# A change to a kernel

A Trainium2 kernel in raw Bass. Each change is traced through the code before it is run; then its result is given, and at the end why.

## The inputs

From the reference program:

~~~python
D_MODEL = 1024
BATCH = 1
SEQ = 256
DEPTH = 2
N_MIXERS = 4
D_FF = 2816
N_MOD = 9
EPS = 1e-6
Q_BLOCK = 128
GRID_W = 64
POOL_WINDOWS = (2, 4, 8, 16)
N_POOL = len(POOL_WINDOWS)
POOL_GROUP = D_MODEL // N_POOL
DIFF_HEADS = 8
DIFF_HEAD_DIM = D_MODEL // DIFF_HEADS // 2
DIFF_V_DIM = 2 * DIFF_HEAD_DIM
ROPE_THETA = 500000.0
ROT_DIM = DIFF_HEAD_DIM // 4
GQA_HEADS = 8
GQA_KV_HEADS = 2
GQA_HEAD_DIM = D_MODEL // GQA_HEADS
GQA_GROUP = GQA_HEADS // GQA_KV_HEADS
GQA_Q_DIM = GQA_HEADS * GQA_HEAD_DIM
GQA_KV_DIM = GQA_KV_HEADS * GQA_HEAD_DIM
AXIAL_THETA = 10000.0
AXIAL_DIM = GQA_HEAD_DIM // 2
CONV_WIDTH = 3
DEPTH_2 = 1
A_HEADS = 8
A_HEAD_DIM = 64
A_WIDTH = A_HEADS * A_HEAD_DIM
MOBA_BLOCK = 256
MOBA_TOPK = 3
MOBA_QCHUNK = 32
ROPE_THETA_2 = 10000.0
B_HEADS = 4
B_HEAD_DIM = 128
B_WIDTH = B_HEADS * B_HEAD_DIM
MLSTM_CHUNK = 64
CONV_WIDTH_2 = 4
D_FF_2 = ((8 * D_MODEL + 3 * 256 - 1) // (3 * 256)) * 256
NORM_EPS = 1e-6
IN_WIDTH = sum(IN_SIZES)
def setup_inputs(seed=0):
    out = dict(first_inputs(seed))
    for name, value in second_inputs(seed + 1).items():
        if name != "x":
            out[name + "_2"] = value
    return out
def setup_inputs(seed=0):
    import zlib
    import numpy as np
    out = dict(_drawn_inputs(seed))
    spreads = {}
    factors = {'norm_mix_g_2': 5.071,
     'b_igate_2': 200.0,
     'mlstm_norm_g_2': 23.625,
     'norm_ffn_g_2': 11.063,
     'norm_final_g_2': 21.585}
    for name, (base, spread) in spreads.items():
        noise = np.random.default_rng([zlib.crc32(name.encode()), seed]).standard_normal(out[name].shape)
        drawn = base * np.exp(spread * noise) if base else spread * noise
        out[name] = __import__('jax').numpy.asarray(drawn.astype(out[name].dtype))
    for name, factor in factors.items():
        out[name] = (out[name] * factor).astype(out[name].dtype)
    return out
~~~

## The kernel

This version passes the check below. Parts that the changes do not touch are left out, as marked.

~~~python
import math
from collections import namedtuple
from contextlib import ExitStack
import numpy as np
import concourse.bass as bass
from concourse import mybir
F32 = mybir.dt.float32
F32R = mybir.dt.float32r
ALU = mybir.AluOpType
ACT = mybir.ActivationFunctionType
AX = mybir.AxisListType
P = 128
D = 1024
S = 256
TB = S // P
KT = D // P
# ... lines 17 to 19 left out
BLK = 512
# ... lines 21 to 24 left out
NMOD = 9
MCH = 512
A, B, T, M = 4, 5, 6, 7
# ... lines 28 to 36 left out
class Nth:
    def __init__(self, first, i=None, per=0):
        self.first, self.i, self.per = first, i, per
        self.at = first if i is None else i * per + first
    def back(self, k):
        return self.first - k if self.i is None else self.i * self.per + (self.first - k)
    def lap(self, size):
# ... lines 44 to 48 left out
    def next(self, name):
        n = self.n.get(name, 0)
        self.n[name] = n + 1
        if self.i is None:
            return Nth(n)
        return Nth(n, self.i, self.per[name])
    def seen(self, name):
        n = self.n.get(name, 0)
        return n if self.i is None else self.i * self.per[name] + n
# ... lines 58 to 98 left out
def build(nc, d, out):
    ctx = ExitStack()
    def sb(name, cols, dt=F32, parts=P):
        return ctx.enter_context(nc.sbuf_tensor(name, [parts, cols], dt))
    def sem(name):
        return ctx.enter_context(nc.semaphore(name))
    with ctx:
        ps = ctx.enter_context(nc.psum_tensor("ps", [P, 8, BLK], F32))
# ... lines 107 to 116 left out
        arena = sb("arena", 9984)
        ident = sb("ident", P)
        ones = sb("ones", P)
        cols = sb("cols", 104)
        modb = sb("modb", 2 * NMOD * KT)
        modc = sb("modc", 2 * NMOD * KT)
        scol = sb("scol", KT)
# ... lines 124 to 129 stand in the diff
        xnt = xn[:, :].rearrange("p (t n) -> p t n", t=TB)
        nth = nthi[:, :].rearrange("p (k s) -> p k s", k=KT)
        ntl = ntlo[:, :].rearrange("p (k s) -> p k s", k=KT)
        hth = hthi[:, :].rearrange("p (b k s) -> p b k s", b=2, k=2)
        htl = htlo[:, :].rearrange("p (b k s) -> p b k s", b=2, k=2)
        C_NORM, C_C, C_MIX, C_FFN, C_CONV = 0, 48, 56, 64, 72
# ... lines 136 to 142 left out
        class Arena:
            def __init__(self):
                self.at = 0
            def take(self, n, parts=P):
                self.at += n
                assert self.at <= 9984, self.at
                return arena[0:parts, self.at - n:self.at]
# ... lines 150 to 155 stand in the diff
        row = arena[:, 9984 - D:9984]
        ar = Arena()
        ar.at = 4 * MCH * 2 + MCH + TB * FFW
        padded = ar.take(2 * (S + 16)).rearrange("p (k s) -> p k s", k=2)
        win = [ar.take(2 * (S + 16)).rearrange("p (k s) -> p k s", k=2) for _ in range(2)]
# ... lines 161 to 182 left out
        ar.at = rest
# ... lines 184 to 186 left out
        ar.at = rest
# ... lines 188 to 201 left out
        raw_landed = [sem(f"raw_landed{i}") for i in range(RAW)]
        w_hi, w_lo, w_used = sem("w_hi"), sem("w_lo"), sem("w_used")
        filled = {b: sem(f"filled{b}") for b in (A, B, T, M)}
        drained = {b: sem(f"drained{b}") for b in (A, B, T, M)}
        sums_done = sem("sums_done")
        sums_read = [sem("sums_read0"), sem("sums_read1")]
        silu_done = sem("silu_done")
# ... lines 209 to 220 stand in the diff
            sem("row_landed"), sem("edge_landed"), sem("attn_landed"), sem("mix_landed"), sem("late_landed"))
        consts_set, cact_ready = sem("consts_set"), sem("cact_ready")
        out_done, y_ready = sem("out_done"), sem("y_ready")
        dve_chain, pool_chain, act_chain = sem("dve_chain"), sem("pool_chain"), sem("act_chain")
        pool_diff, pool_hi, pool_lo = sem("pool_diff"), sem("pool_hi"), sem("pool_lo")
        lam_prod, lam_exp = sem("lam_prod"), sem("lam_exp")
        roped = sem("roped")
        top_ready, probs_ready, mix_ready, head_out, out_copied = (
            sem("top_ready"), sem("probs_ready"), sem("mix_ready"), sem("head_out"), sem("out_copied"))
        heads_v, heads_rstd, heads_normed = sem("heads_v"), sem("heads_rstd"), sem("heads_normed")
        conv_in, conv_sum, conv_out, conv_done = sem("conv_in"), sem("conv_sum"), sem("conv_out"), sem("conv_done")
        gated = sem("gated")
        mask_landed, attention_over = sem("mask_landed"), sem("attention_over")
        rows_step, rows_act, rows_done = sem("rows_step"), sem("rows_act"), sem("rows_done")
        hb_ready, den_abs = sem("hb_ready"), sem("den_abs")
        den_ready, decay_in, decay_out = sem("den_ready"), sem("decay_in"), sem("decay_out")
        y_done, merged = sem("y_done"), sem("merged")
        def kn(w, k0, k, c0, n):
            return w.rearrange("(k p) n -> p k n", p=P)[:, k0:k0 + k, c0:c0 + n]
        ffns = [(d["ffn_w_gu"][0, 0], d["ffn_w_down"][0, 0]), (d["ffn_w_gu"][0, 1], d["ffn_w_down"][0, 1]),
# ... lines 241 to 248 stand in the diff
        pool_pieces = [(d["pool_w"].rearrange("g (k p) n -> p (g k) n", p=P), 8)]
        qkv_pieces = pieces_of_matrix(d["diff_w_qkv"], range(0, 3 * D, BLK))
        wo_pieces = pieces_of_matrix(d["diff_w_o"], (0, BLK))
# ... lines 252 to 263 left out
        class Chain:
            def __init__(self, eng, s):
                self.eng, self.s, self.n = eng, s, 0
            def link(self, ins):
                ins.then_inc(self.s, 1)
                self.n += 1
            def wait(self):
                self.eng.wait_ge(self.s, self.n)
# ... lines 272 to 274 left out
        def _(sp):
            n = Tally()
            def free_slot(p):
                if p.i is not None or p.first >= RAW:
                    sp.wait_ge(w_hi, p.back(RAW - 2))
                    sp.wait_ge(w_lo, p.back(RAW - 2))
                s = p.first % RAW
                return raw[:, s * PIECE:(s + 1) * PIECE], raw_landed[s]
            def load_gu(w, j, k0):
                dst, landed = free_slot(n.next("piece"))
                dst = dst.rearrange("p (k g n) -> p k g n", k=4, g=2)
                src = w.rearrange("(k p) (g n) -> p k g n", p=P, g=2)
                for g in range(2):
                    sp.dma_start(dst[:, :, g, :], src[:, k0:k0 + 4, g, bass.ds(j * FFW, FFW)]).then_inc(landed, 16)
            def load_down(w, j):
                dst, landed = free_slot(n.next("piece"))
                dst = dst.rearrange("p (k n) -> p k n", k=2)
                src = w.rearrange("(j k p) n -> p k j n", p=P, k=2)
# ... lines 293 to 295 left out
            def ffn(f):
                gu, down = ffns[f]
# ... lines 298 to 306 left out
                load_down(down, STEPS - 1)
            def matrix(pieces):
                for src, k in pieces:
                    dst, landed = free_slot(n.next("piece"))
                    dst = dst.rearrange("p (k n) -> p k n", k=k)
# ... lines 312 to 317 stand in the diff
            sp.dma_start(prow[64:72, :], d["norm_ffn_g_2"].rearrange("a (k p) -> (a k) p", p=P)).then_inc(prm_landed, 16)
            sp.dma_start(prow[72:104, :], d["conv_w_2"].rearrange("a j (k p) -> (a j k) p", p=P)).then_inc(prm_landed, 16)
            for l in range(2):
                sp.dma_start(brow[l], d["mod_b"][l, :].rearrange("(k p) -> k p", p=P)).then_inc(prm_landed, 16)
            sp.dma_start(ident[:, :], d["ident"]).then_inc(ident_landed, 16)
            sp.dma_start(x, d["x"][0].rearrange("(t p) n -> p t n", p=P)).then_inc(x_landed, 16)
# ... lines 324 to 335 left out
            for t in range(TB):
                sp.wait_ge(y_ready, t + 1)
                sp.dma_start(out[0, t * P:(t + 1) * P, :], xnt[:, t, :]).then_inc(out_done, 16)
            sp.wait_ge(out_done, 16 * TB)
        @block.tensor
        def _(pe):
            n = Tally()
            def piece():
                p = n.next("piece")
                pe.wait_ge(w_lo, p.back(-2))
                s = p.first % RING
                return whi[:, s * PIECE:(s + 1) * PIECE], wlo[:, s * PIECE:(s + 1) * PIECE]
            def bank(b):
                f = n.next(b)
                if f.first:
                    pe.wait_ge(drained[b], f.at)
                return ps[:, b, :]
            def three(o, hi, lo, wh, wl, start, stop):
                pe.matmul(o, hi, wh, start=start, stop=False)
                pe.matmul(o, hi, wl, start=False, stop=False)
                return pe.matmul(o, lo, wh, start=False, stop=stop)
            def turned(t, h, first):
                pe.wait_ge(nt_lo, 4 * first + 2 * t + h + 1)
            def columns(kt, first):
                o = [None, None]
                for h in range(kt // 4):
                    wh, wl = piece()
                    wh = wh.rearrange("p (k n) -> p k n", k=4)
                    wl = wl.rearrange("p (k n) -> p k n", k=4)
                    for t in range(TB):
                        if h == 0:
                            o[t] = bank((A, B)[t])
                        if first is not None:
                            turned(t, h, first)
                        for k in range(4):
                            kk = 4 * h + k
                            mm = three(o[t], nth[:, kk, t * P:(t + 1) * P], ntl[:, kk, t * P:(t + 1) * P],
                                       wh[:, k, :], wl[:, k, :], kk == 0, kk == kt - 1)
                        if t == 0 and h == kt // 4 - 1:
                            mm.then_inc(filled[A], 1)
                    mm.then_inc(w_used, 1)
# ... lines 377 to 379 left out
            def down(par, start, stop, s=None):
                wh, wl = piece()
                wh = wh.rearrange("p (k h n) -> p k h n", k=2, h=2)
                wl = wl.rearrange("p (k h n) -> p k h n", k=2, h=2)
                for t in range(TB):
                    if start:
                        sums_free(t, s)
                    for h in range(2):
                        for k in range(2):
                            mm = three(ps[:, 2 * t + h, :], hth[:, par, k, t * P:(t + 1) * P],
                                       htl[:, par, k, t * P:(t + 1) * P], wh[:, k, h, :], wl[:, k, h, :],
                                       start and k == 0, stop and k == 1)
# ... lines 392 to 397 stand in the diff
                o = bank(T)
                for k in range(2):
                    for t in range(TB):
                        mm = pe.transpose(o[:, (2 * k + t) * P:(2 * k + t + 1) * P],
                                          sil[:, t, k * P:(k + 1) * P], ident[:, :])
                mm.then_inc(filled[T], 1)
            def sum_chunk():
                c = n.next("chunk")
                pe.wait_ge(acc_step, c.at * KT + KT)
                o = bank(M)
# ... lines 408 to 413 stand in the diff
                for h, b in enumerate((M, T)):
                    pe.matmul(bank(b), ones[:, :], xn[:, h * BLK:(h + 1) * BLK], start=True, stop=True)\
                      .then_inc(filled[b], 1)
# ... lines 417 to 440 stand in the diff
                step(1, True)
                if MOD_LOOP[f][2][0]:
                    sum_chunk()
                with pe.Fori(0, (STEPS - 3) // 2) as i:
                    n.enter(i, pe_turn(f))
                    for e in range(2):
                        step(e, False)
# ... lines 448 to 454 stand in the diff
                    gate_rows()
# ... lines 456 to 466 stand in the diff
                wl = wl.rearrange("p (k n) -> p k n", k=KT)
                s = n.next("sums").at
                for t in range(TB):
# ... lines 470 to 476 left out
                    if t == 0:
                        mm.then_inc(sums_done, 1)
                mm.then_inc(w_used, 1)
            def onto_sums(halves, first, k0=0):
                s = n.next("sums").at
                for c in range(2):
                    for h in range(halves):
                        wh, wl = piece()
                        wh = wh.rearrange("p (k n) -> p k n", k=4)
                        wl = wl.rearrange("p (k n) -> p k n", k=4)
                        for t in range(TB):
# ... lines 488 to 490 left out
                            for k in range(4):
                                kk = k0 + 4 * h + k
                                mm = three(ps[:, 2 * t + c, :], nth[:, kk, t * P:(t + 1) * P],
                                           ntl[:, kk, t * P:(t + 1) * P], wh[:, k, :], wl[:, k, :],
                                           h == 0 and k == 0, h == halves - 1 and k == 3)
                            if c == 1 and h == halves - 1 and t == 0:
                                mm.then_inc(sums_done, 1)
# ... lines 498 to 504 stand in the diff
                pe.wait_ge(drained[B], n.seen(B))
                def scores(h):
                    o = bank(T)
                    for i, c0 in enumerate((0, D)):
# ... lines 509 to 511 left out
                    mm.then_inc(filled[T], 1)
                    pe.wait_ge(drained[T], n.seen(T))
                    for c, b in enumerate((A, B)):
# ... lines 515 to 519 left out
                        mm.then_inc(filled[b], 1)
                def mix(h):
# ... lines 522 to 527 left out
                    mm.then_inc(filled[M], 1)
# ... lines 529 to 548 left out
            def second_mix():
                first = n.next("turned").at
                pe.wait_ge(mix_landed, 16 * 4)
                o = bank(M)
                for t in range(TB):
                    for k in range(KT):
# ... lines 555 to 561 stand in the diff
                    pe.wait_ge(conv_in, 2 * b + 2)
                    for t in range(TB):
                        o = bank((T, M)[t])
                        for q in range(4):
                            mm = pe.transpose(o[:, q * P:(q + 1) * P], convin[:, t, q * P:(q + 1) * P], ident[:, :])
                        mm.then_inc(filled[(T, M)[t]], 1)
# ... lines 568 to 571 left out
                for r in range(HA // 2):
# ... lines 573 to 577 left out
                    mm.then_inc(filled[T], 1)
                    pe.wait_ge(drained[T], n.seen(T))
                    for e in range(2):
# ... lines 581 to 584 left out
                        pe.matmul(o[:, P:3 * P], qkTa[rows, P:S], qkTa[rows, S:2 * S], start=True, stop=True)\
                          .then_inc(filled[A], 1)
# ... lines 587 to 590 left out
                        mm.then_inc(filled[M], 1)
# ... lines 592 to 614 left out
                for h in range(HB):
# ... lines 616 to 626 left out
                    pe.matmul(o[:, 129:258], scT[:, S:S + P], vbx[:, 1, h, :], start=False, stop=True)\
                      .then_inc(filled[B], 1)
# ... lines 629 to 632 left out
                first = n.next("turned").at
# ... lines 634 to 641 left out
            def for_b(first):
                wh, wl = piece()
                wh = wh.rearrange("p (k n) -> p k n", k=4)
                wl = wl.rearrange("p (k n) -> p k n", k=4)
                for t in range(TB):
# ... lines 647 to 651 left out
                    if t == 0:
                        mm.then_inc(filled[A], 1)
                mm.then_inc(w_used, 1)
            pe.sem_inc(w_used, 1)
            pe.wait_ge(prm_landed, 16 * 7)
            pe.wait_ge(ident_landed, 16)
            o = bank(A)
            pe.transpose(o[:, 0:NROWS], prow[0:NROWS, :], ident[0:NROWS, 0:NROWS])
# ... lines 660 to 667 stand in the diff
            pool()
            turn_join()
            ffn(1, True)
# ... lines 671 to 681 left out
        def _(act):
            n = Tally()
            own = Chain(act, act_chain)
            def make_hi():
                p = n.next("piece")
                act.wait_ge(raw_landed[p.first % RAW], p.lap(RAW) * 32 + 32)
                if p.i is not None or p.first >= RING:
                    act.wait_ge(w_used, p.back(RING - 2))
# ... lines 690 to 692 left out
            def split(k):
                for _ in range(k):
                    make_hi()
            def full(b):
                f = n.next(b)
                act.wait_ge(filled[b], (n.next("small B") if b == B else f).at + 1)
                return ps[:, b, :]
# ... lines 700 to 715 left out
            def step(par, k, ahead=3):
                steps(None, k, ahead)
                inner_hi(par)
# ... lines 719 to 731 left out
            def join(split_too=True, squared=1):
                n.next("join")
                for t in range(TB):
                    for _ in range(squared):
                        squares(t)
                    for h in range(2):
# ... lines 738 to 741 left out
                        if split_too:
                            act.wait_ge(drained[b], f.at + 1)
                            nc.scalar.activation(nth[:, 4 * h:4 * h + 4, t * P:(t + 1) * P],
                                                 xnt[:, t, h * BLK:(h + 1) * BLK].rearrange("p (k s) -> p k s", k=4),
                                                 ACT.Copy).then_inc(nt_hi, 1)
            def turned_hi():
                for t in range(TB):
                    for h in range(2):
                        o = full(((A, B), (T, M))[t][h])
                        nc.scalar.activation(nth[:, 4 * h:4 * h + 4, t * P:(t + 1) * P],
                                             o.rearrange("p (k s) -> p k s", k=4), ACT.Copy).then_inc(nt_hi, 1)
            def skip_chunks(k):
                for _ in range(k):
                    n.next(M)
# ... lines 756 to 770 left out
                    gate_rows(0.5)
            def pool():
                for g in range(4):
                    act.wait_ge(pool_diff, g + 1)
                    src = win[(g + 1) % 2][:, :, 8:8 + S]
                    nc.scalar.activation(nth[:, 2 * g:2 * g + 2, :], src, ACT.Copy).then_inc(pool_hi, 1)
                gate_rows(1.0)
                split(1)
            def diff_attention():
                for b in range(6):
                    split(2)
                    f = n.next(A)
                    act.wait_ge(filled[A], f.at + 1)
# ... lines 784 to 822 left out
            def second_mix():
# ... lines 824 to 874 left out
                act.wait_ge(filled[T], n.seen(T))
                own.link(nc.scalar.activation(va_rows[0], ps[0:4, T, S:2 * S], ACT.Abs))
                own.wait()
                own.link(nc.scalar.activation(va_rows[0], va_rows[0], ACT.Exp, scale=-1.0))
                own.wait()
# ... lines 880 to 902 left out
                for c in range(2):
                    n.next(A)
                    n.next(B)
                    split(1)
# ... lines 907 to 914 stand in the diff
            join()
            ffn(0, True)
            join(False)
# ... lines 918 to 933 left out
        def _(dve):
# ... lines 935 to 944 left out
            def split(k):
                for _ in range(k):
                    make_lo()
            def full(b):
                f = n.next(b)
                dve.wait_ge(filled[b], (n.next("small B") if b == B else f).at + 1)
                return ps[:, b, :]
            def full_with_piece(b, pieces_behind):
                n.next(b)
                dve.wait_ge(w_used, n.seen("piece") - (pieces_behind - 1))
                return ps[:, b, :]
            def add_chunk():
                c = n.next("chunk")
                for k in range(KT):
                    if k % 4 == 0:
                        dve.wait_ge(mod_landed[k // 4], c.at * 16 + 16)
                    src = mraw[k // 4][:, k % 4, :]
                    if k == 0:
                        e = v.tensor_scalar(acc, src, cact[:, 0:1], None, ALU.mult)
                    else:
                        dve.wait_ge(acc_step, c.at * KT + k)
                        e = v.scalar_tensor_tensor(acc, src, cact[:, k:k + 1], acc, ALU.mult, ALU.add)
                    e.then_inc(acc_step, 1)
            def keep_chunk(at):
# ... lines 969 to 974 stand in the diff
                for t, b in enumerate((A, B)):
                    if t == 0:
                        f = n.next(A)
# ... lines 978 to 984 left out
            def inner_lo(par):
                f = n.next(T)
                dve.wait_ge(ht_hi, n.next("inner").at + 1)
                at = slice(par * BLK, (par + 1) * BLK)
                v.tensor_tensor(htlo[:, at], ps[:, T, :], hthi[:, at].bitcast(F32), ALU.subtract)\
# ... lines 990 to 999 stand in the diff
                turns = (STEPS - 1) // 2 - (f == 4)
                with dve.Fori(0, turns) as i:
                    n.enter(i, {"piece": 6, A: 2, B: 2, T: 2, "silu": 4, "inner": 2,
                                **({M: per, "chunk": per} if per else {})})
# ... lines 1004 to 1024 left out
            def joined(t, gated, by_piece):
                s = n.next("sums 0") if t == 0 else n.next("sums 1")
                if t == 0:
                    dve.wait_ge(sums_done, s.at + 1)
                else:
                    dve.wait_ge(w_used, n.seen("piece") - (by_piece - 1))
                o = ps[:, 2 * t:2 * t + 2, :].rearrange("p b n -> p (b n)")
                if gated:
# ... lines 1033 to 1035 left out
                    v.tensor_tensor(xnt[:, t, :], o, gate[:, :], ALU.mult).then_inc(sums_read[t], 1)
# ... lines 1037 to 1039 left out
                else:
                    v.tensor_tensor(x[:, t, :], x[:, t, :], o, ALU.add).then_inc(sums_read[t], 1)
                    dve.wait_ge(sums_read[t], s.at + 1)
            def join(g_cols, shift=None, scale=None, sums=True, gated=True, by_piece=2, split_too=True,
                     final=False):
                if scale is not None:
                    own.link(v.scalar_tensor_tensor(scol[:, :], scale, 1.0, g_cols, ALU.add, ALU.mult))
                    own.wait()
                    g_cols = scol[:, :]
                for t in range(TB):
                    if sums:
                        joined(t, gated, by_piece)
                        if gated:
                            own.wait()
# ... lines 1054 to 1057 left out
                    if final:
                        r, nx = n.next("rstd"), n.next("x")
                        if t == 0:
                            dve.wait_ge(row_landed, 32)
                        dve.wait_ge(rstd_done, r.at + 1)
# ... lines 1063 to 1071 stand in the diff
                        for q in range(4):
                            k = 4 * h + q
                            e = v.tensor_scalar(xnt[:, t, k * P:(k + 1) * P], o[:, q * P:(q + 1) * P],
                                                g_cols[:, k:k + 1], None if shift is None else shift[:, k:k + 1],
                                                ALU.mult, *(() if shift is None else (ALU.add,)))
                        e.then_inc(drained[b], 1)
                    if split_too:
                        for h in range(2):
                            dve.wait_ge(nt_hi, n.next("turned half").at + 1)
                            at = nth[:, 4 * h:4 * h + 4, t * P:(t + 1) * P]
                            v.tensor_tensor(ntl[:, 4 * h:4 * h + 4, t * P:(t + 1) * P],
                                            xnt[:, t, h * BLK:(h + 1) * BLK].rearrange("p (k s) -> p k s", k=4),
                                            at.bitcast(F32), ALU.subtract).then_inc(nt_lo, 1)
            def turned_lo():
                for t in range(TB):
                    for h in range(2):
# ... lines 1088 to 1091 left out
                        dve.wait_ge(nt_hi, n.next("turned half").at + 1)
                        v.tensor_tensor(ntl[:, 4 * h:4 * h + 4, t * P:(t + 1) * P],
                                        ps[:, b, :].rearrange("p (k s) -> p k s", k=4),
                                        nth[:, 4 * h:4 * h + 4, t * P:(t + 1) * P].bitcast(F32), ALU.subtract)\
                         .then_inc(nt_lo, 1)
                        v.engine_nop().then_inc(drained[b], 1)
            def pool():
# ... lines 1099 to 1101 left out
                for g, w in enumerate(WINDOWS):
                    own.wait()
# ... lines 1104 to 1106 left out
                    own.wait()
                    src, lo, hi = padded, 1, S + 16
                    own.link(v.tensor_tensor(win[0][:, :, 1:hi], src[:, :, 0:hi - 1], src[:, :, 1:hi], ALU.add))
                    for j in range(1, g + 1):
                        m = 1 << (j - 1)
                        src, dst = win[(j - 1) % 2], win[j % 2]
                        lo, hi = lo + m, hi - m
                        own.wait()
                        own.link(v.tensor_tensor(dst[:, :, lo:hi], src[:, :, lo - m:hi - m], src[:, :, lo + m:hi + m],
                                                 ALU.add))
                    own.wait()
# ... lines 1118 to 1124 left out
                    own.wait()
                    diff = win[(g + 1) % 2][:, :, 8:8 + S]
                    v.scalar_tensor_tensor(diff, o[:, :, 8:8 + S], 1.0 / w, padded[:, :, 8:8 + S],
                                           ALU.mult, ALU.subtract).then_inc(pool_diff, 1)
                    dve.wait_ge(pool_hi, g + 1)
# ... lines 1130 to 1135 stand in the diff
                dve.wait_ge(drained[M], n.seen(M))
                dve.wait_ge(drained[T], n.seen(T))
                dve.wait_ge(row_landed, 16)
                own.link(v.tensor_tensor(gate[:, :], gate[:, :], row, ALU.mult))
                own.wait()
            def diff_attention():
# ... lines 1142 to 1150 left out
                own.wait()
# ... lines 1152 to 1155 left out
                own.wait()
                own.link(v.tensor_scalar(lam[:, 5:6], lam[:, 4:5], LAM_INIT, None, ALU.subtract))
                own.wait()
# ... lines 1159 to 1195 left out
            def second_mix():
# ... lines 1197 to 1208 left out
                for b in range(2):
# ... lines 1210 to 1220 left out
                    for q in range(4):
# ... lines 1222 to 1228 left out
                        for j in range(4):
                            tap = cols[:, C_CONV + 8 * j + k:C_CONV + 8 * j + k + 1]
                            src = pad[:, j:j + S]
# ... lines 1232 to 1344 left out
                for t in range(TB):
                    s = n.next("sums 0") if t == 0 else n.next("sums 1")
                    if t == 0:
                        dve.wait_ge(sums_done, s.at + 1)
                    else:
                        dve.wait_ge(w_used, n.seen("piece") - 1)
# ... lines 1351 to 1354 left out
                for c in range(2):
# ... lines 1356 to 1364 left out
                    own.wait()
# ... lines 1366 to 1368 left out
                own.wait()
# ... lines 1370 to 1372 left out
                split(4)
            v.engine_nop().then_inc(w_lo, 1)
            o = full(A)
            v.tensor_copy(cols[:, :], o[:, 0:NROWS]).then_inc(cols_copied, 1)
# ... lines 1377 to 1387 stand in the diff
            join(*modulated(0, 0), sums=False)
            ffn(0, True)
            join(*modulated(0, 1), split_too=False)
# ... lines 1391 to 1403 left out
            for t in range(TB):
# ... lines 1405 to 1410 left out
                dve.wait_ge(rstd_done, r.at + 1)
# ... lines 1412 to 1414 left out
        def _(pool):
# ... lines 1416 to 1418 left out
            def load_chunk(layer, chunk):
                c = n.next("chunk")
                src = d["mod_w"][layer].rearrange("(k p) n -> p k n", p=P)
                for h in range(2):
                    if c.first:
# ... lines 1424 to 1429 stand in the diff
                layer, first, pat = MOD_LOOP[f]
                per = sum(pat)
                if per:
                    with pool.Fori(0, (STEPS - 1) // 2) as i:
                        n.enter(i, {"chunk": per})
                        for k in range(per):
                            load_chunk(layer, i * per + (first + k))
                        n.leave((STEPS - 1) // 2)
            def diagonals(layer, v):
# ... lines 1439 to 1445 stand in the diff
                        pool.wait_ge(sq_done, r + 1)
                        g.tensor_scalar(ss[:, t:t + 1], ss[:, t:t + 1], 1.0 / D, EPS, ALU.mult, ALU.add)\
                         .then_inc(rstd_v, 1)
# ... lines 1449 to 1454 stand in the diff
                own.link(g.tensor_scalar(hss[:, 0:k], hss[:, 0:k], 1.0 / width, EPS, ALU.mult, ALU.add))
                own.wait()
                g.tensor_tensor(hss[:, 0:k], hss[:, 0:k], power[:, 0:1].to_broadcast([P, k]), ALU.pow)\
                 .then_inc(heads_rstd, 1)
            def rope(x1, x2, cos, sin, tmp):
                own.wait()
# ... lines 1461 to 1464 left out
                own.wait()
                g.tensor_tensor(x1, tmp[0], tmp[1], ALU.subtract)
                own.link(g.tensor_tensor(x2, tmp[2], tmp[3], ALU.add))
            def skip(k=1, **kw):
                for name, b in (("a", A), ("b", B), ("t", T), ("m", M)):
                    n.n[b] = n.n.get(b, 0) + kw.get(name, 0) * k
# ... lines 1471 to 1476 left out
            def diag_of(layer, v):
                pool.wait_ge(drained[M], n.seen(M))
                diagonals(layer, v)
                skip(t=1, m=1)
            g.memset(power[:, :], -0.5).then_inc(consts_set, 1)
# ... lines 1482 to 1489 stand in the diff
            join()
# ... lines 1491 to 1497 stand in the diff
            ffn(1)
            pool.wait_ge(nt_lo, 8)
            diag_of(0, 8)
# ... lines 1501 to 1506 left out
            pool.wait_ge(nt_lo, 12)
# ... lines 1508 to 1512 left out
            pool.wait_ge(nt_lo, 16)
            pool.wait_ge(attn_landed, 48)
            for t in range(TB):
# ... lines 1516 to 1520 left out
                own.wait()
# ... lines 1522 to 1547 left out
            pool.wait_ge(nt_lo, 28)
            pool.wait_ge(mix_landed, 64)
            for t in range(TB):
# ... lines 1551 to 1555 left out
                own.wait()
# ... lines 1557 to 1564 left out
            skip(t=1, m=1)
            skip(HB, a=1, b=1, t=1)
            pool.wait_ge(drained[B], n.seen(B))
# ... lines 1568 to 1580 stand in the diff
    build(nc, args, out)
    result = run_bass_kernel_spmd(nc, [{f"in_{name}": a for name, a in arrays.items()}], core_ids=[0])
    return result.results[0]["out"]
~~~

## The check

Each version is built for the chip and then run in the instruction-level simulator with its race detector on. The run must end, and the outputs must be finite and agree with the reference within bounds. A version can fail by a data race, a semaphore race, a deadlock, NaN or inf, wrong values, a read of memory that it has not written, or a refusal by the build. The simulator fills memory that was never written with NaN and refuses most reads of bytes that still belong to an earlier tile. The race detector takes semaphore waits and drains, with what follows from them, as order. Queue order serves between TensorE's matmuls and transposes, except in the row-tile case below; on another engine it does not order a compute instruction's write after an earlier compute instruction's read, whatever the distance. It also counts as data races, when nothing orders them, two engines on one PSUM bank and 32-partition quadrant, reads included; two matmuls from different row tiles of one tiling mode into one bank and quadrant; and two Pool instructions in which different Q7 cores both read or both write the same 16 partitions, the cores being counted from each operand's start partition. A wait on an engine's compute instruction covers its earlier compute instructions. Most reads of SBUF or PSUM bytes last written under another tensor's name are refused, padding included.

## Change 1, to the kernel above

~~~diff
--- before.py
+++ after.py
@@ -124,6 +124,7 @@
         cact = sb("cact", KT)
         ss = sb("ss", 2)
         rstd = sb("rstd", 2)
+        rdiag = sb("rdiag", TB * P)
         power = sb("power", 2)
         small = sb("small", 96)
         x = xres[:, :].rearrange("p (t n) -> p t n", t=TB)
@@ -150,6 +151,8 @@
         ar = Arena()
         mraw = [ar.take(4 * MCH).rearrange("p (k n) -> p k n", k=4) for _ in range(2)]
         acc = ar.take(MCH)
+        mfirst = mraw + [arena[:, 5504 + 4 * MCH * i:5504 + 4 * MCH * (i + 1)].rearrange("p (k n) -> p k n", k=4)
+                         for i in range(2)]
         sil = ar.take(TB * FFW).rearrange("p (t n) -> p t n", t=TB)
         prow = ar.take(P)
         brow = [ar.take(P, 72) for _ in range(2)]
@@ -209,12 +212,13 @@
         h_ready = sem("h_ready")
         ht_hi, ht_lo = sem("ht_hi"), sem("ht_lo")
         mod_landed = [sem("mod_landed0"), sem("mod_landed1")]
-        mod_read = [sem("mod_read0"), sem("mod_read1")]
+        first_landed, first_used = [sem(f"first_landed{i}") for i in range(4)], sem("first_used")
+        c_landed = sem("c_landed")
         acc_step, acc_ready, acc_used, modc_ready = sem("acc_step"), sem("acc_ready"), sem("acc_used"), sem("modc_ready")
         diag_ready, gate_ready, gate_step = sem("diag_ready"), sem("gate_ready"), sem("gate_step")
         gate_used = sem("gate_used")
         x_ready, x_step, sq_done, rstd_v, rstd_done = sem("x_ready"), sem("x_step"), sem("sq_done"), sem("rstd_v"), sem("rstd_done")
-        xn_ready, hf_ready, nt_hi, nt_lo = sem("xn_ready"), sem("hf_ready"), sem("nt_hi"), sem("nt_lo")
+        rdiag_ready, hf_ready, nt_hi, nt_lo = sem("rdiag_ready"), sem("hf_ready"), sem("nt_hi"), sem("nt_lo")
         x_landed, prm_landed, ident_landed = sem("x_landed"), sem("prm_landed"), sem("ident_landed")
         cols_copied = sem("cols_copied")
         row_landed, edge_landed, attn_landed, mix_landed, late_landed = (
@@ -241,8 +245,9 @@
                 (d["ffn_w_gu"][1, 0], d["ffn_w_down"][1, 0]), (d["ffn_w_gu"][1, 1], d["ffn_w_down"][1, 1]),
                 (d["w_gate_up_2"][0], d["w_down_2"][0])]
         MOD_FIRST = [(0, j) for j in range(4)]
-        MOD_STEP0 = [[(0, 4), (0, 5)], [(0, 16), (0, 17)], [(1, 10), (1, 11), (1, 17)], [], []]
-        MOD_LOOP = [(0, 6, (1, 1)), (1, 0, (1, 1)), (1, 12, (1, 0)), (0, 0, (0, 0)), (0, 0, (0, 0))]
+        MOD_STEP0 = [[(0, 4)], [(1, 11)], [(1, 17)], [], []]
+        MOD_LOOP = [(0, 5, (1, 1)), (1, 0, (1, 1)), (1, 12, (1, 0)), (0, 0, (0, 0)), (0, 0, (0, 0))]
+        MOD_POOL = [(0, 15), (0, 16), (0, 17), (1, 10)]
         in_blocks = [0, 512, 1024, 1536, 2048, 2560, 3072, 3592, 4104, 4616, 5128]
         def pieces_of_matrix(w, blocks, kt=KT):
             return [(kn(w, k0, 4, c0, BLK), 4) for c0 in blocks for k0 in range(0, kt, 4)]
@@ -312,6 +317,7 @@
                     for h in range(2):
                         sp.dma_start(dst[:, h * k // 2:(h + 1) * k // 2, :],
                                      src[:, h * k // 2:(h + 1) * k // 2, :]).then_inc(landed, 16)
+            sp.dma_start(cact[:, :], d["c_cols"]).then_inc(c_landed, 16)
             sp.dma_start(prow[0:48, :], d["norm_g"].rearrange("l j (k p) -> (l j k) p", p=P)).then_inc(prm_landed, 16)
             sp.dma_start(prow[48:56, :], d["c"].rearrange("a (k p) -> (a k) p", p=P)).then_inc(prm_landed, 16)
             sp.dma_start(prow[56:64, :], d["norm_mix_g_2"].rearrange("a (k p) -> (a k) p", p=P)).then_inc(prm_landed, 16)
@@ -392,6 +398,32 @@
                     if stop and t == 0:
                         mm.then_inc(sums_done, 1)
                 mm.then_inc(w_used, 1)
+            def down_piece():
+                wh, wl = piece()
+                return (wh.rearrange("p (k h n) -> p k h n", k=2, h=2),
+                        wl.rearrange("p (k h n) -> p k h n", k=2, h=2))
+            def down_block(w, par, t, stop):
+                wh, wl = w
+                for h in range(2):
+                    for k in range(2):
+                        mm = three(ps[:, 2 * t + h, :], hth[:, par, k, t * P:(t + 1) * P],
+                                   htl[:, par, k, t * P:(t + 1) * P], wh[:, k, h, :], wl[:, k, h, :],
+                                   False, stop and k == 1)
+                return mm
+            def first_columns(first):
+                w = [tuple(a.rearrange("p (k n) -> p k n", k=4) for a in piece()) for _ in range(2)]
+                for t, b in enumerate((A, B)):
+                    o = bank(b)
+                    for h in range(2):
+                        turned(t, h, first)
+                        for k in range(4):
+                            kk = 4 * h + k
+                            mm = three(o, nth[:, kk, t * P:(t + 1) * P], ntl[:, kk, t * P:(t + 1) * P],
+                                       w[h][0][:, k, :], w[h][1][:, k, :], kk == 0, kk == KT - 1)
+                        if t:
+                            mm.then_inc(w_used, 1)
+                        elif h:
+                            mm.then_inc(filled[A], 1)
             def turn_inner():
                 pe.wait_ge(drained[A], n.seen(A))
                 pe.wait_ge(drained[B], n.seen(B))
@@ -408,6 +440,15 @@
                 for q in range(MCH // P):
                     mm = pe.matmul(o[:, q:q + 1], acc[:, q * P:(q + 1) * P], ones[:, 0:1], start=True, stop=True)
                 mm.then_inc(filled[M], 1)
+            def own_chunk(h0, lap):
+                o = bank(M)
+                for h in range(2):
+                    pe.wait_ge(first_landed[h0 + h], 16 * lap)
+                    for q in range(MCH // P):
+                        for k in range(4):
+                            mm = pe.matmul(o[:, 4 * h + q:4 * h + q + 1], mfirst[h0 + h][:, k, q * P:(q + 1) * P],
+                                           cact[:, 4 * h + k:4 * h + k + 1], start=(k == 0), stop=(k == 3))
+                    mm.then_inc((first_used, filled[M])[h], 1)
             def gate_rows():
                 g = n.next("gate")
                 pe.wait_ge(diag_ready, g.at + 1)
@@ -417,24 +458,28 @@
             def turn_join():
                 j = n.next("join")
                 for t in range(TB):
-                    pe.wait_ge(xn_ready, j.at * 2 + t + 1)
+                    pe.wait_ge(rdiag_ready, j.at * 2 + t + 1)
                     for h in range(2):
-                        turn_half(xnt, t, h)
-            def turn_half(src, t, h):
+                        turn_half(x, t, h, rdiag[:, t * P:(t + 1) * P])
+            def turn_half(src, t, h, times=None):
                 b = ((A, B), (T, M))[t][h]
                 o = bank(b)
                 for q in range(4):
-                    mm = pe.transpose(o[:, q * P:(q + 1) * P], src[:, t, (4 * h + q) * P:(4 * h + q + 1) * P],
-                                      ident[:, :])
+                    tile = src[:, t, (4 * h + q) * P:(4 * h + q + 1) * P]
+                    if times is None:
+                        mm = pe.transpose(o[:, q * P:(q + 1) * P], tile, ident[:, :])
+                    else:
+                        mm = pe.matmul(o[:, q * P:(q + 1) * P], tile, times, start=True, stop=True)
                 mm.then_inc(filled[b], 1)
             def ffn(f, gated):
                 first, s = n.next("turned").at, n.next("sums").at
-                columns(KT, first)
+                first_columns(first)
                 turn_inner()
-                for _ in MOD_STEP0[f]:
-                    sum_chunk()
                 def step(par, start):
                     columns(KT, None)
+                    if start:
+                        for _ in MOD_STEP0[f]:
+                            sum_chunk()
                     pe.wait_ge(drained[T], n.seen(T))
                     down(1 - par, start, False, s)
                     turn_inner()
@@ -448,7 +493,11 @@
                         if MOD_LOOP[f][2][1 - e]:
                             sum_chunk()
                     n.leave((STEPS - 3) // 2)
-                step(0, False)
+                columns(KT, None)
+                pe.wait_ge(drained[T], n.seen(T))
+                before = down_piece()
+                down_block(before, 1, 0, False)
+                turn_inner()
                 if MOD_LOOP[f][2][1]:
                     sum_chunk()
                 if gated:
@@ -456,11 +505,16 @@
                     pe.wait_ge(drained[T], n.seen(T) - 1)
                 else:
                     pe.wait_ge(drained[T], n.seen(T))
-                down(0, False, True)
+                last = down_piece()
+                down_block(last, 0, 0, True).then_inc(sums_done, 1)
+                down_block(before, 1, 1, False).then_inc(w_used, 1)
+                down_block(last, 0, 1, True).then_inc(w_used, 1)
             def pe_turn(f):
                 k = sum(MOD_LOOP[f][2])
                 return {"piece": 6, A: 2, B: 2, T: 2, **({M: k, "chunk": k} if k else {})}
             def pool():
+                for j in range(4):
+                    own_chunk(0, 3 + j)
                 gate_rows()
                 wh, wl = piece()
                 wh = wh.rearrange("p (k n) -> p k n", k=KT)
@@ -498,7 +552,8 @@
                         mm.then_inc(w_used, 1)
             def diff_attention():
                 first = n.next("turned").at
-                for _ in range(6):
+                first_columns(first)
+                for _ in range(5):
                     columns(KT, first)
                 pe.wait_ge(roped, 2)
                 pe.wait_ge(drained[A], n.seen(A))
@@ -555,7 +610,8 @@
                         mm = pe.matmul(o[:, 8 * t:8 * t + 8], xnt[:, t, k * P:(k + 1) * P], w8[:, k, :],
                                        start=(k == 0), stop=(k == KT - 1))
                 mm.then_inc(filled[M], 1)
-                for b in range(3):
+                first_columns(first)
+                for b in range(2):
                     columns(KT, first)
                 for b in range(2):
                     columns(KT, first)
@@ -660,8 +716,9 @@
             pe.transpose(o[:, 128:200], brow[0][:, :], ident[0:72, 0:72])
             pe.transpose(o[:, 256:328], brow[1][:, :], ident[0:72, 0:72]).then_inc(filled[A], 1)
             pe.wait_ge(consts_set, 3)
-            for _ in MOD_FIRST:
-                sum_chunk()
+            pe.wait_ge(cact_ready, 1)
+            for j in range(4):
+                own_chunk(2 * (j % 2), j // 2 + 1)
             turn_join()
             ffn(0, True)
             turn_join()
@@ -907,8 +964,8 @@
                 turned_hi()
                 split(4)
             act.sem_inc(w_hi, 1)
-            act.wait_ge(cols_copied, 3)
-            nc.scalar.activation(cact[:, :], cols[:, C_C:C_C + KT], ACT.Silu).then_inc(cact_ready, 1)
+            act.wait_ge(c_landed, 16)
+            nc.scalar.activation(cact[:, :], cact[:, :], ACT.Silu).then_inc(cact_ready, 1)
             n.next(A)
             skip_chunks(len(MOD_FIRST))
             split(2)
@@ -969,6 +1026,11 @@
                 o = full(M)
                 v.tensor_tensor(modc[:, bass.ds(at, 4)], o[:, 0:4], modb[:, bass.ds(at, 4)], ALU.add)\
                  .then_inc(drained[M], 1)
+            def keep_own_chunk(at):
+                o = full(M)
+                own.link(v.tensor_tensor(modc[:, at:at + 4], o[:, 0:4], modb[:, at:at + 4], ALU.add))
+                own.wait()
+                v.tensor_tensor(modc[:, at:at + 4], o[:, 4:8], modc[:, at:at + 4], ALU.add).then_inc(drained[M], 1)
             def chunk_at(layer, chunk):
                 return layer * NMOD * KT + chunk * 4
             def inner(k, ahead=3):
@@ -990,10 +1052,11 @@
                  .then_inc(drained[T], 1)
             def ffn(f, gated):
                 split(3)
+                for _ in MOD_STEP0[f]:
+                    add_chunk()
                 inner(3)
                 inner_lo(0)
                 for l, c in MOD_STEP0[f]:
-                    add_chunk()
                     keep_chunk(chunk_at(l, c))
                 layer, first, pat = MOD_LOOP[f]
                 per = sum(pat)
@@ -1063,9 +1126,7 @@
                         v.scalar_tensor_tensor(x[:, t, :], x[:, t, :], rstd[:, t:t + 1], row, ALU.mult, ALU.mult)\
                          .then_inc(x_ready, 1)
                         dve.wait_ge(x_ready, nx.at + 1)
-                    r = n.next("rstd")
-                    dve.wait_ge(rstd_done, r.at + 1)
-                    v.tensor_scalar(xnt[:, t, :], x[:, t, :], rstd[:, t:t + 1], None, ALU.mult).then_inc(xn_ready, 1)
+                    n.next("rstd")
                     for h in range(2):
                         b = ((A, B), (T, M))[t][h]
                         o = full(b)
@@ -1130,6 +1191,7 @@
                     own.link(v.tensor_tensor(ntl[:, 2 * g:2 * g + 2, :], diff, nth[:, 2 * g:2 * g + 2, :].bitcast(F32),
                                              ALU.subtract))
                     v.engine_nop().then_inc(pool_lo, 1)
+                    keep_own_chunk(chunk_at(*MOD_POOL[g]))
                 split(1)
                 n.next(M)
                 n.next(T)
@@ -1377,11 +1439,9 @@
             v.tensor_copy(modb[:, 0:72], o[:, 128:200]).then_inc(cols_copied, 1)
             v.tensor_copy(modb[:, 72:144], o[:, 256:328]).then_inc(cols_copied, 1)
             v.engine_nop().then_inc(drained[A], 1)
-            dve.wait_ge(cact_ready, 1)
+            split(2)
             for l, c in MOD_FIRST:
-                add_chunk()
-                keep_chunk(chunk_at(l, c))
-            split(2)
+                keep_own_chunk(chunk_at(l, c))
             def modulated(layer, j):
                 return norm_col(layer, j), mod_cols(layer, 3 * j), mod_cols(layer, 3 * j + 1)
             dve.wait_ge(drained[M], n.seen(M))
@@ -1424,6 +1484,13 @@
                         pool.wait_ge(acc_step, c.at * KT + (4 * h + 4 - KT))
                     pool.dma_start(mraw[h], src[:, 4 * h:4 * h + 4, bass.ds(chunk * MCH, MCH)])\
                         .then_inc(mod_landed[h], 16)
+            def load_own_chunk(layer, chunk, h0, used=None):
+                src = d["mod_w"][layer].rearrange("(k p) n -> p k n", p=P)
+                for h in range(2):
+                    if used is not None:
+                        pool.wait_ge((first_used, filled[M])[h], used[h])
+                    pool.dma_start(mfirst[h0 + h], src[:, 4 * h:4 * h + 4, chunk * MCH:(chunk + 1) * MCH])\
+                        .then_inc(first_landed[h0 + h], 16)
             def load_chunks(f):
                 for l, c in MOD_STEP0[f]:
                     load_chunk(l, c)
@@ -1439,7 +1506,7 @@
                 cols_ = mod_cols(layer, v)
                 g.tensor_tensor(diag, ident[:, :].unsqueeze(1).to_broadcast([P, KT, P]),
                                 cols_.unsqueeze(2).to_broadcast([P, KT, P]), ALU.mult).then_inc(diag_ready, 1)
-            def rms(times=1):
+            def rms(times=1, turn=True):
                 for t in range(TB):
                     for _ in range(times):
                         r = n.next("rstd").at
@@ -1449,6 +1516,10 @@
                         pool.wait_ge(rstd_v, r + 1)
                         g.tensor_tensor(rstd[:, t:t + 1], ss[:, t:t + 1], power[:, 0:1], ALU.pow)\
                          .then_inc(rstd_done, 1)
+                    if turn:
+                        pool.wait_ge(rstd_done, r + 1)
+                        g.tensor_scalar(rdiag[:, t * P:(t + 1) * P], ident[:, :], rstd[:, t:t + 1], None, ALU.mult)\
+                         .then_inc(rdiag_ready, 1)
             def pool_signal(s):
                 g.engine_nop().then_inc(s, 1)
             def head_rms(k, width):
@@ -1482,8 +1553,10 @@
             g.memset(ones[:, :], 1.0).then_inc(consts_set, 1)
             g.memset(small[:, :], 0.0).then_inc(consts_set, 1)
             pool.wait_ge(consts_set, 3)
-            for l, c in MOD_FIRST:
-                load_chunk(l, c)
+            for j, (l, c) in enumerate(MOD_FIRST):
+                load_own_chunk(l, c, 2 * (j % 2), None if j < 2 else (j - 1, j - 1))
+            pool.wait_ge(first_used, 4)
+            pool.wait_ge(filled[M], 4)
             skip(a=1, m=len(MOD_FIRST))
             pool.dma_start(row, broadcast(d["pool_scale"], D)).then_inc(row_landed, 16)
             pool.dma_start(edge.rearrange("p g e j -> p (g e j)"), d["edge"]).then_inc(edge_landed, 16)
@@ -1491,7 +1564,12 @@
             ffn(0)
             pool.wait_ge(nt_lo, 4)
             diag_of(0, 2)
+            pool.wait_ge(acc_step, KT * n.n["chunk"])
+            load_own_chunk(*MOD_POOL[0], 0)
             join()
+            for j in range(1, 4):
+                load_own_chunk(*MOD_POOL[j], 0, (4 + j, n.n[M] + j))
+            skip(m=4)
             pool.wait_ge(pool_lo, 4)
             diag_of(0, 5)
             join()
@@ -1568,13 +1646,14 @@
             head_rms(2 * HB, P)
             join()
             pool.dma_start(row, broadcast(d["norm_final_g_2"], D)).then_inc(row_landed, 16)
-            rms()
+            rms(turn=False)
 def kernel(**inputs):
     import concourse.bacc as bacc
     from concourse.bass_utils import run_bass_kernel_spmd
     nc = bacc.Bacc("TRN2", target_bir_lowering=False, num_devices=1)
     arrays = {name: np.ascontiguousarray(inputs[name]) for name in INPUTS}
     arrays.update(constants())
+    arrays["c_cols"] = np.ascontiguousarray(arrays["c"].reshape(KT, P).T)
     args = {name: nc.dram_tensor(f"in_{name}", a.shape, mybir.dt.from_np(a.dtype), kind="ExternalInput").ap()
             for name, a in arrays.items()}
     out = nc.dram_tensor("out", (1, S, D), F32, kind="ExternalOutput").ap()
~~~

### Trace

1. Hunks in order.
   - SBUF: `rdiag` added; `mfirst` is `mraw` plus two arena blocks at column 5504.
   - Semaphores: `mod_read` and `xn_ready` go; `first_landed`, `first_used`, `c_landed` and `rdiag_ready` come.
   - Tables: `MOD_STEP0` is shortened, the first entry of `MOD_LOOP` goes from 6 to 5, `MOD_POOL` added.
   - sync: loads `c_cols` into `cact`.
   - PE: `down_piece`, `down_block`, `first_columns` and `own_chunk` (bank M) added; `turn_half` multiplies x by `rdiag`; `ffn` has a new first block and a new tail; `pool()` opens with four `own_chunk`; the two mixers and the start are altered.
   - ACT: only the Silu at the start, in place on `cact` after `c_landed`.
   - DVE: `keep_own_chunk`; `add_chunk` hoisted; the `xnt` scaling removed from `join`; `keep_own_chunk` inside `pool()`.
   - Pool: `load_own_chunk`; `rms` builds `rdiag`; pool-mixer loads, `skip(m=4)`, last `rms(turn=False)`.
   - Host: `c_cols`.

2. Arena space. mraw takes 0..4096, acc to 4608, sil (2*256) to 5120, prow to 5248, two brow to 5504. So `mfirst[2]` is 5504..7552 and `mfirst[3]` 7552..9600. `row` is 8960..9984, and `padded` and `win` start at 5120; both overlap. Can the row DMA land under a matmul that reads `mfirst[3]`? Pool issues it only after `pool.wait_ge(first_used, 4)` and `pool.wait_ge(filled[M], 4)`, which cover all eight half chunks. The overlap is harmless.

3. First loads. Pool: j=0 to blocks 0,1; j=1 to 2,3; j=2 to 0,1 after first_used>=1 and filled[M]>=1; j=3 to 2,3 after 2 and 2. PE: `own_chunk(2 * (j % 2), j // 2 + 1)` waits 16, 16, 32, 32. These agree, and each landed semaphore has one load in flight, because the reload waits for the matmuls, which waited for the first landing.

4. Chunk coverage. STEPS is 11, so five loop turns. f=0: chunk (0,4), then 0,5..0,14. `MOD_POOL`: 0,15..0,17 and 1,10. f=1: 1,11 and 1,0..1,9. f=2: 1,17 and 1,12..1,16. With `MOD_FIRST` that makes 36 of 36.

5. PSUM grouping in `own_chunk`. Each column of M gets k=0..3 in succession with start at k=0. A start clears the bits of the whole bank, but a finished column is not added to again, and the Trainium skill's PSUM page says that only bits are cleared. The halves land in columns 0:4 and 4:8 and DVE adds them with one PSUM input per instruction. Legal and correct.

6. `cact`. Do DVE's later `add_chunk` reads lack the removed `dve.wait_ge(cact_ready, 1)`? PE waits cact_ready before its first own chunk, and DVE's `keep_own_chunk` waits filled[M] from it. Order follows.

7. `rdiag`. Pool reads `ident` in the first `rms`; the sync DMA is covered because Pool waited `first_used`, incremented by PE after `pe.wait_ge(ident_landed, 16)`. PE waits `rdiag_ready` at j*2+t+1, and Pool increments it once per t in each turned join. `x.T @ diag(rstd)` gives the scaled transpose. A later rewrite follows printed nt_lo waits, which stand behind PE's turns.

8. `ffn` tail on PE. `before` and `last` are held together; the blocks run t=0 (before), t=0 (last, `sums_done`), t=1 (before, `w_used`), t=1 (last, `w_used`). Two pieces, two increments, and the accumulators continue without start. `first_columns` likewise gives two increments, at t=1, h=0 and h=1. Counts hold.

9. Bank M tallies around the pool mixer. Let N be the uses of M up to the end of the `turn_join` before `pool()`.
   - PE: own chunks are uses N..N+3, raising filled[M] to N+4; `gate_rows` is use N+4, raising it to N+5.
   - DVE: `keep_own_chunk(chunk_at(*MOD_POOL[g]))` takes `full(M)` four times, then `n.next(M)` for the gate. It agrees.
   - Pool: `skip(m=4)` before `diag_of(0, 5)`. It agrees.
   - ACT: its `pool()` prints as four `pool_diff` waits with activations, then `gate_rows(1.0)`, `split(1)`. No hunk touches it, and it holds no `skip_chunks(4)`.
   Does ACT count M at all? `skip_chunks` does only `n.next(M)`, and the unchanged start calls `skip_chunks(len(MOD_FIRST))` for four chunks that ACT does not read. So every chunk on M needs a skip there. Could ACT's `ffn` supply it? Its lines are left out and unchanged; a skip taken from `MOD_STEP0` and `MOD_LOOP` would count the 11 chunks that f=0 really issues, and nothing unchanged can name `MOD_POOL`.

10. Following ACT from there. The body of ACT's `gate_rows` is left out, but `full(b)` waits `f.at + 1`. For the gate ACT holds f=N, so it waits filled[M] >= N+1, while the gate matmul makes it N+5. ACT reaches the call after `act.wait_ge(pool_diff, 4)`. DVE issues the fourth difference after three `keep_own_chunk` calls, so filled[M] is at least N+3 and the wait is already met. Nothing then orders an ACT read of bank M after PE's fourth `own_chunk` (use N+3) or after the gate matmul (use N+4). PE's waits, drained[M] >= N+3 for use N+3 and N+4 for use N+4, do not order it either: DVE's three drains meet the first. The read and the matmul writes share bank and quadrants. The skill's PSUM page calls a TensorE write against a ScalarE read there a collision.

11. Could a T wait rescue the gate? PE fills M, then T; if the hidden body waited on T first, the gate read would be ordered. The tally would still stay four low. In the next ACT `join`, `act.wait_ge(drained[b], f.at + 1)` for M at t=1, h=1 would be met four drains early, and the copy of `xnt` into `nth` would run unordered against DVE's writes to `xnt`. That is a data race too.

12. Secondary effect. An early ACT drain of M also lets `drained[M]` be raised by ACT and DVE in either order, so PE's gate wait at N+4 could be met by different increments. This comes after the ACT read. The remaining pool loads, `(4 + j, n.n[M] + j)`, wait first_used 5, 6, 7 and filled[M] N+1..N+3, which match step 9.

13. Weighing. Layout, loads, coverage, `rdiag` and the `ffn` tail close. The four pool-time uses of bank M are counted by PE, DVE and Pool and not by ACT. ACT's wait on M for the gate would therefore pass four fills early, giving an unordered ACT read against PE writes in one bank, before any wrong value reaches the output. The exact body of ACT's `gate_rows` is not visible, but the following join leads to the same class. The forecast is a data race, with a semaphore race on `drained[M]` the nearest rival.

Verdict before the run: it fails with a data race (chance of passing: 6 in 100).

### Result

The version failed with a data race.

~~~text
RaceCondition: Single-core race (core 0)
READ(modb) without proper synchronization with prior op WRITE(modb) which is DVE instruction #3, but this READ is only synchronized with DVE instructions through #0.
Prior Instruction I-6692 : DVE TensorCopy out=[dt.float32@modb_set:[[144, 128], [1, 72]]] in=[dt.float32@ps_set+2176:[[4096, 128], [1, 72]]]  update:S[cols_copied]++1
Current Instruction I-6700 : DVE TensorTensor wait:S[filled7]>=1 out=[dt.float32@modc_set:[[144, 128], [1, 4]]] in=[dt.float32@ps_set+3584:[[4096, 128], [1, 4]], dt.float32@modb_set:[[144, 128], [1, 4]]] op=AluOpType.add  update:S[dve_chain]++1
~~~

## Trying a fix

The message says that the DVE TensorTensor I-6700 reads `modb` after waiting only `filled7` >= 1, while DVE TensorCopy I-6692, instruction #3, wrote it; DVE is ordered through #0 only. The copies raise `cols_copied` to 3. Formerly ACT waited for 3 before Silu, and DVE waited `cact_ready` before reading `modb`, so the copies were ordered. The change makes Silu wait `c_landed` and removes `dve.wait_ge(cact_ready, 1)`; PE's fill of bank M no longer implies the copies. A repair must order DVE behind its own copies: a wait for `cols_copied` 3 before the first `keep_own_chunk` covers `modb` and `cols`, and leaves Silu early. Separately, steps 9 and 10 show ACT's bank M tally four short in `pool()`; `skip_chunks(len(MOD_POOL))` before `gate_rows(1.0)` supplies it.

~~~diff
--- before.py
+++ after.py
@@ -832,4 +832,5 @@
                     src = win[(g + 1) % 2][:, :, 8:8 + S]
                     nc.scalar.activation(nth[:, 2 * g:2 * g + 2, :], src, ACT.Copy).then_inc(pool_hi, 1)
+                skip_chunks(len(MOD_POOL))
                 gate_rows(1.0)
                 split(1)
@@ -1441,4 +1442,5 @@
             v.engine_nop().then_inc(drained[A], 1)
             split(2)
+            dve.wait_ge(cols_copied, 3)
             for l, c in MOD_FIRST:
                 keep_own_chunk(chunk_at(l, c))
~~~

The three copies raise `cols_copied` before the new wait, so it cannot deadlock, and it orders both tables for DVE. With four skips ACT waits for `filled[M]` N+5, the gate's own fill, which PE issues after the fourth DVE drain. The skip likely matches the hidden `gate_rows` body. Remaining risks are left-out lines: the ring depth while `before` is held, and the pieces split ahead of `first_columns` in the mixers. Chance of passing: 72 in 100.

The patched version passed the check.

The run confirms that both patched places together pass; it was not run on a chip. `dve.wait_ge(cols_copied, 3)` cures the fault the message names, and the early Silu and loads stay. It holds DVE only behind its own copies. The four skips were never run alone: that the miscount is real is likely, but it rests on left-out bodies, as the forecast's "likely" admits, and so no run proves that hunk.

## Why change 1 failed

The rule comes from the message and the check: program order on DVE does not cover a read of what DVE wrote. The Trainium skill's VectorE page also says that its DRAIN makes no such read safe. Before the change the path through ACT's Silu gave that order. A chip would likely be unharmed (not run): the same page measured that one intervening DVE op removes the stale read, and the second `modb` copy intervenes.

The trace in hindsight. Right class by a wrong cause. Steps 9 to 13 decided it on ACT's tally of bank M; the message names DVE's read of `modb` at the start. Step 5 holds for the PSUM grouping, but it passed the first add without asking what orders its read of `modb`. Step 6 followed the deleted wait for `cact` only and missed the `cols_copied` it carried. Step 13 ranks the ACT read first; `modb` comes earlier. Step 7 is too broad on `rdiag`: the rewrite in the join after the pool mixer follows `pool.wait_ge(pool_lo, 4)`, since the join before that mixer raises no `nt_lo`. The chunk coverage of step 4 holds.

Steps 10 to 12 rested on the left-out body of ACT's `gate_rows` and, for the next `join`, on left-out lines of ACT's `join`.

To carry over. When a wait is deleted or an engine's wait is pointed at another semaphore, list every buffer that the old chain ordered, here `modb` beside `cact`, and check each later read, same-engine reads on DVE included.
